# A change to a kernel

A Trainium2 kernel in raw Bass. Each change is traced through the code before it is run; then its result is given, and at the end why.

## The inputs

From the reference program:

~~~python
D_MODEL = 1024
BATCH = 1
SEQ = 512
DEPTH = 1
CHUNK = 64
N_LEFT_CHUNKS = 8
BAND = (N_LEFT_CHUNKS + 1) * CHUNK
A_HEADS = 8
A_HEAD_DIM = 64
A_WIDTH = A_HEADS * A_HEAD_DIM
REL_CLIP = 256
B_HEADS = 8
B_HEAD_DIM = 64
B_WIDTH = B_HEADS * B_HEAD_DIM
IDX_HEADS = 8
IDX_DIM = 32
TOPK_MAX = 256
Q_BLOCK = 128
ROPE_THETA = 500000.0
ROT_DIM_B = B_HEAD_DIM // 4
ROT_DIM_IDX = IDX_DIM // 4
EPS = 1e-6
NEG = -1e30
SPLIT_SIZES = (
    A_WIDTH, A_WIDTH, A_WIDTH, A_WIDTH,
    B_WIDTH, B_HEAD_DIM, B_HEAD_DIM, B_WIDTH,
    IDX_HEADS * IDX_DIM, IDX_DIM, IDX_HEADS,
    D_MODEL, D_MODEL,
)
IN_WIDTH = sum(SPLIT_SIZES)
DEPTH_2 = 2
N_MIXERS = 2
N_A_LAYERS = (DEPTH_2 + 1) // 2
N_B_LAYERS = DEPTH_2 // 2
HG_HEADS = 6
HG_KDIM = 128
HG_VDIM = 128
HG_CHUNK = 64
HG_F = HG_HEADS * HG_KDIM
HG_V = HG_HEADS * HG_VDIM
MLA_HEADS = 6
MLA_Q_LORA = 384
MLA_KV_LORA = 256
MLA_NOPE = 128
MLA_ROPE = 64
MLA_QK = MLA_NOPE + MLA_ROPE
MLA_VDIM = 128
ROPE_THETA_2 = 10000.0
MIX_W = 768
def setup_inputs(seed=0):
    out = dict(first_inputs(seed))
    for name, value in second_inputs(seed + 1).items():
        if name != "x":
            out[name + "_2"] = value
    return out
def setup_inputs(seed=0):
    import zlib
    import numpy as np
    out = dict(_drawn_inputs(seed))
    spreads = {}
    factors = {'norm_gain': 3.452,
     'b_merge': 8.0,
     'rel_bias': 5.569,
     'mix_norm_g_2': 3.402,
     'ffn_norm_g_2': 2.84,
     'mem_norm_g_2': 8.0,
     'mem_q_norm_g_2': 8.0,
     'mem_k_norm_g_2': 8.0,
     'conv_b_2': 2.913,
     'hg_lb_logits_2': 2.902,
     'hg_out_norm_g_2': 4.622,
     'mla_qa_norm_g_2': 8.0,
     'mla_kva_norm_g_2': 8.0,
     'mla_q_norm_g_2': 8.0,
     'mla_k_norm_g_2': 8.0}
    for name, (base, spread) in spreads.items():
        noise = np.random.default_rng([zlib.crc32(name.encode()), seed]).standard_normal(out[name].shape)
        drawn = base * np.exp(spread * noise) if base else spread * noise
        out[name] = __import__('jax').numpy.asarray(drawn.astype(out[name].dtype))
    for name, factor in factors.items():
        out[name] = (out[name] * factor).astype(out[name].dtype)
    return out
~~~

## The kernel

This version passes the check below. Parts that the changes do not touch are left out, as marked.

~~~python
import itertools
from contextlib import ExitStack
import numpy as np
import concourse.bass as bass
from concourse import mybir
F32 = mybir.dt.float32
F32R = mybir.dt.float32r
I32 = mybir.dt.int32
I8 = mybir.dt.int8
ALU = mybir.AluOpType
ACT = mybir.ActivationFunctionType
P = 128
TOK = 512
# ... lines 14 to 22 left out
DH = 64
# ... lines 24 to 33 left out
SLAB = 1024
COLS = {}
def _col(name, n):
    COLS[name] = (sum(c for _, c in COLS.values()), n)
# ... lines 38 to 44 stand in the diff
class Job:
    def __init__(self, slabs, banks, kts, empties):
        self.slabs, self.banks, self.kts, self.empties = slabs, banks, kts, empties
        self.done = slabs[-1] + 1
    def bank(self, t=0):
        return PLACE[self.banks[t]]
def plan_stream():
    jobs, emptied, place, before, n, u, at_ = {}, [], [], [], 0, 0, 0
    count = {"act": 0, "dve": 0}
    latest = {}
    def add(name, nslab, nbank, kts, who, among=(0, 1, 2, 3)):
        nonlocal n, u, at_
        jobs[name] = Job(list(range(n, n + nslab)), list(range(u, u + nbank)), kts, who)
        n += nslab
        for _ in range(nbank):
            count[who] += 1
            emptied.append((who, count[who]))
            b = among[at_ % len(among)]
            at_ = at_ % len(among) + 1
# ... lines 64 to 77 left out
    at_ = 0
    for k in range(KD):
        add(f"za{k}", 1, 1, KD, "act", (2, 4))
    at_ = 0
# ... lines 82 to 99 left out
    at_ = 0
# ... lines 101 to 104 left out
    at_ = 0
# ... lines 106 to 114 left out
    assert at_ % 4 == 0
# ... lines 116 to 129 left out
    at_ = 0
    add("uv1", 1, NT, 2, "act", (4, 3, 0, 1))
    at_ = 0
# ... lines 133 to 156 left out
HEADS, GROUPS = plan_heads()
# ... lines 158 to 174 left out
def build(nc, stream, xt_in, memt_in, pars, convp, consts, rope_tabs, toep, masks8, resets, cz_in, pos_in, out):
    with ExitStack() as ctx:
        BASE = 16512
        KB = 1024
        def at(name, shape, kb, dt=F32):
            return nc.alloc_sbuf_tensor_at(name, shape, dt, offset=BASE + int(kb * KB))
        def bank(name):
            return ctx.enter_context(nc.psum_tensor(name, [P, TOK], F32))
        def sem(name):
            return ctx.enter_context(nc.semaphore(name))
# ... lines 185 to 190 left out
        CONST = at("CONST", [P, 7, P], 80)
        IDENT, ONES, BONES, ROTB, ROTI, ROTM, CHB = (CONST[:, i, :] for i in range(7))
# ... lines 193 to 201 left out
        TMP = at("TMP", [P, 2, TOK], 110)
        ST = at("ST", [P, 32], 114)
        NR = at("NR", [P, NT, 1], 114.25)
        HR = at("HR", [P, 2, 24, 1], 114.375)
        KS = at("KS", [P, 1, NT], 114.625)
        MX8 = at("MX8", [P, 8], 114.75)
        A0 = 115
# ... lines 209 to 222 left out
        VB = at("VB", [P, NT, DH], A0 + 64)
# ... lines 224 to 242 left out
        HB = at("HB", [P, HG, TOK], A0 + 0)
# ... lines 244 to 248 left out
        MSK = at("MSK", [P, 7 * DH + P], A0 + 72, I8)
        MSKI = at("MSKI", [P, 7 * DH + P], A0 + 76, I32)
# ... lines 251 to 261 left out
        QR = at("QR", [P, 3, TOK], A0 + 32)
# ... lines 263 to 267 left out
        ANG = at("ANG", [P, 3, TOK], A0 + 0)
        RQM = at("RQM", [P, 16], 114.6875)
        MS = at("MS", [P, 48], 114.8125)
        VAR, EPSV, VKV2, ROOTS, IVAR, EPSQ, EPSM, VSCALE = (MS[:, a:b] for a, b in (
            (0, 4), (4, 8), (8, 16), (16, 24), (24, 28), (28, 32), (32, 36), (36, 40)))
        CKH = at("CKH", [P, 2, TOK], A0 + 72, F32R)
        CKL = at("CKL", [P, 2, TOK], A0 + 76, F32R)
# ... lines 275 to 280 stand in the diff
        def keys_and_queries(h, m):
            return bass.AP(tensor=HKQ[:, h, :].tensor, offset=TOK * h,
                           ap=[[2 * HG * TOK, P], [2 * m, TOK // (2 * m)], [HG * TOK + m, 2], [1, m]])
        DBS = ctx.enter_context(nc.psum_tensor("DB", [P, 4, TOK], F32))
        SC = [bank(f"SC{i}") for i in range(2)]
        TB = bank("TB")
        OB = bank("OB")
        DB = [DBS[:, i, :] for i in range(4)] + [TB[:, :]]
        RB = [TB, OB]
        RH = [RS, SB[:, 1, :]]
        LOGIT = (SC[0], SC[1], TB, OB)
        RELU = (SB[:, 0, :], SB[:, 1, :], PB[:, 0, :], PB[:, 1, :])
        SUMS_AT = {"mk": (SC[0], 0), "qm0": (SC[0], 16), "hoa": (TB, 16), "hob": (TB, 32), "hoc": (TB, 40),
                   "qm1": (OB, 12), "qn": (SC[0], 28), "kn": (SC[0], 52)}
# ... lines 295 to 306 left out
        def col(name, i=0):
            c = COLS[name][0] + i
            return PAR[:, c:c + 1]
# ... lines 310 to 343 left out
        lat_ss = sem("lat_ss")
# ... lines 345 to 355 left out
        root_sq = sem("root_sq")
        sum_made = sem("sum_made")
        x_back = sem("x_back")
# ... lines 359 to 364 stand in the diff
        iacc_done = sem("iacc_done")
        qk_done = sem("qk_done")
        bm_done = sem("bm_done")
# ... lines 368 to 378 left out
        hs_sq = sem("hs_sq")
# ... lines 380 to 398 left out
        sin_done = sem("sin_done")
        sin_neg = sem("sin_neg")
        dve_chain = sem("dve_chain")
        act_chain = sem("act_chain")
        arena_free = sem("arena_free")
        gain_done = sem("gain_done")
# ... lines 405 to 423 left out
        def steps_a():
            for p in range(4):
                for i in range(NT):
                    for e in range(2):
                        r = slice(DH * e, DH * e + DH)
                        w = P * (i + 1)
                        h = 2 * p + e
                        yield dict(qk=[(QA[r, p, P * i:P * i + P], KA[r, p, 0:w])], w=w,
                                   bias=TP[:, p % 2, e, TOK - w:TOK],
                                   v=[VA[:, s, DH * h:DH * h + DH] for s in range(i + 1)],
                                   bank=OUT2[p % 2], o=OUT2[p % 2][r, P * i:P * i + P], first=(i == 0 and e == 0), last=(i == NT - 1 and e == 1),
                                   kind="a", grp=p)
        def steps_b():
            for p in range(4):
                for i in range(NT):
                    for e in range(2):
                        r = slice(DH * e, DH * e + DH)
# ... lines 441 to 590 left out
        def _(pe):
            mm = nc.tensor.matmul
# ... lines 593 to 644 left out
            def token_tiles(name, hi, lo, n, tiles=NT, xready=None):
                job = JOBS[name]
                per = job.kts // len(job.slabs)
                for j, sl in enumerate(job.slabs):
                    s = sl % SPLIT
                    for kk in range(per):
# ... lines 651 to 657 left out
                        for t in range(tiles):
# ... lines 659 to 662 left out
                            mm(o, hi(k)[:, ts], WH[:, s, c], start=(k == 0), stop=False)
                            mm(o, lo(k)[:, ts], WH[:, s, c], start=False, stop=False)
                            last = mm(o, hi(k)[:, ts], WL[:, s, c], start=False, stop=(k == job.kts - 1))
# ... lines 666 to 672 left out
            def sum_cols(o, sq, mat, start=True, stop=True, step=None):
                m, nt = mat.shape[-1], sq.shape[-1] // P
                for t in range(nt):
                    c = t * (step or m)
                    last = mm(o[:, c:c + m], sq[:, P * t:P * t + P], mat, start=start and t == 0,
                              stop=stop and t == nt - 1)
                return last
            def spread(o, src):
                for t in range(src.shape[-1] // P):
                    last = nc.tensor.transpose(o[:, P * t:P * t + P], src[:, P * t:P * t + P], IDENT)
                return last
            def norm_sum(q, n=TOK):
                pe.wait_ge(acc_done, ACC[q] + (KD - 1 if q in SQB else 1))
                if q == 3:
                    sum_cols(SC[0][:, 4:8], TMP[:, 1, 0:n], ONES[:, 0:1]).then_inc(ss_done, 1)
                else:
                    sum_cols(SC[0], PB[:, 0 if q in SQB else 2, 0:n], ONES[:, 0:1]).then_inc(ss_done, 1)
            def norm_spread(q, n=TOK):
                pe.wait_ge(rs_ready, rooted(q) + 1)
                if q == 3:
                    spread(OB, TMP[:, 0, 0:n]).then_inc(rs_spread, 1)
                else:
                    spread(SC[1], RS[:, 0:n]).then_inc(rs_spread, 1)
            def attention(seg, banks_read, beside=None, pieces=lambda k: 2 * (k >= 2), third=(), turned=()):
# ... lines 697 to 699 left out
                for k in range(n + 3):
                    if k < n:
# ... lines 702 to 708 left out
                        for a in range(len(pair[0]["qk"])):
                            for s in pair:
                                if s["kind"] == "m1" and s is pair[1]:
                                    pe.wait_ge(qk_done, s["g"])
                                last = mm(s["score"][:, 0:s["w"]], *s["qk"][a], start=(a == 0), stop=(a == len(s["qk"]) - 1))
                                if a == len(s["qk"]) - 1:
                                    last.then_inc(qk_done, 1)
                    for _ in range(pieces(k) if beside is not None else 0):
                        next(beside, None)
                    if k >= 3:
# ... lines 719 to 724 left out
                        for t in range(nv):
                            for e, s in enumerate(pair):
                                last = mm(s["o"], s["v"][t], pt[:, e, P * t:P * t + P], start=(t == 0), stop=(t == nv - 1))
                        last.then_inc(pv_done, 1)
                    if 2 <= k < n + 2:
# ... lines 730 to 733 left out
                        for wait in turned if k == 2 else ():
# ... lines 735 to 737 left out
                            for t in range(s["w"] // P):
                                last = nc.tensor.transpose(tb[:, e, P * t:P * t + P], PROB[s["g"] % 4][:, P * t:P * t + P], IDENT)
                        last.then_inc(tr_done, 1)
# ... lines 741 to 748 stand in the diff
                q0, names, m, nt = GROUPS[group]
                bank_, c0 = SUMS_AT[group]
                idxs = HEADS[names[a]][1]
                c = c0 + m * nt * a
                o, idx = bank_[:, c:c + m * nt], idxs[part]
                mat = BONES[:, 0:P:DH] if m == 2 else ONES[:, 0:1]
                sq = (TMP[:, int(names[a][2]) % 2, :] if group[:2] == "ho" else square_at(idx))[:, 0:P * nt]
                pe.wait_ge(hs_sq, idx + 1)
                if group == "qn":
                    o = bank_[:, c0 + 8 * (a // 2) + (a % 2) * (part == 0):c0 + 8 * (a // 2) + 8]
                    mat = BONES[:, 0:P:DH] if part else mat
                    sum_cols(o, sq, mat, part == 1 and a == 0, part == 0 and a == MLH - 1, 2).then_inc(hs_ss, 1)
                else:
                    sum_cols(o, sq, mat, part == 0, part == len(idxs) - 1).then_inc(hs_ss, 1)
            def head_spread(name, bank_=None):
                q = spread_of(name)
                pe.wait_ge(hs_bc, q + 1)
                if name[:2] == "kn":
                    pe.wait_ge(*((gain_done, 1) if name in ("kn0", "kn1") else (hs_done, HEADS[name][0] - 1)))
                group = name[:2] if name[:2] in GROUPS else name[:3] if name[:3] in GROUPS else name
                n = TOK if group[:2] == "ho" else P * GROUPS[group][3]
                src = HB[:, int(name[2]), :] if group[:2] == "ho" else RH[q % 2]
                if group == "mk":
                    c = slice(MEM * (q % 2), MEM * (q % 2) + MEM)
                    bank_, src = (SC[1], OB)[q // 2][:, c], RH[q // 2][:, c]
                spread(bank_ if bank_ is not None else (SC[1], OB)[q % 2], src[:, 0:n]).then_inc(hs_rb, 1)
            pe.wait_ge(zeros_set, 1)
            for _ in range(5):
                mm(OB[:, :], PT[:, 0, 0:P], PT[:, 0, :], start=True, stop=True)
# ... lines 778 to 781 left out
            pe.wait_ge(*emptied("vbiw"))
# ... lines 783 to 789 left out
            rotate(0, ROTI, IQ[:, 0, :], emptied("iq0"))
            rotate(1, ROTI, IQ[:, 1, :], emptied("iq1"))
            feature_job("qa0", xh, xl)
            rotate(2, ROTI, IK[:, :], emptied("ikb"))
            rotate(3, ROTB, KBT[:, :], emptied("ikb"))
# ... lines 795 to 797 left out
            pe.wait_ge(roped, 4)
            for i in range(1, NT):
                for four in range(IDXH // 4):
                    if n:
                        pe.wait_ge(irelu_done, n)
                    for h in range(4):
                        r = slice(IDXD * h, IDXD * h + IDXD)
                        mm(LOGIT[h][:, 0:P * (i + 1)], IQ[r, four, P * i:P * i + P], IK[r, 0:P * (i + 1)],
# ... lines 806 to 809 left out
            for g in ("qb", "ga", "gb"):
                for k in range(4):
                    feature_job(f"{g}{k}", xh, xl)
                    turned = {("ga", 2): 0, ("ga", 3): 1, ("gb", 0): 2, ("gb", 1): 3}.get((g, k))
                    if turned is not None:
                        rotate(4 + turned, ROTB, QB[:, turned, :], emptied(f"qb{turned}"))
            pe.wait_ge(irelu_done, n)
            pe.wait_ge(*emptied("ka3", dve_emptied))
            pe.wait_ge(*emptied("va"))
            gates = itertools.chain(*(feature_tiles(k, xh, xl) for k in [f"za{k}" for k in range(KD)] + ["zb0"]))
            attention(segments["ab"], [], gates, lambda k: 2 if k < 32 else 1, turned=[emptied("gb3"), (roped, 8)])
# ... lines 821 to 912 left out
            def output_spread(a):
                pe.wait_ge(*((ho_out, 4), (ho_out, 5), emptied("hg4", dve_emptied), (lv_cp, 59), (lv_cp, 60), (ho_out, 6))[a])
# ... lines 915 to 920 left out
            for h in range(HG):
                tiles = GATE_AT.get(h, [1, 2, 3, 4, 5, 7, 7, 8])
                for l in range(10):
                    if l:
                        level(h, l)
                    if h and l == 6:
                        if h == 1:
                            pe.wait_ge(*emptied("hg0", dve_emptied))
# ... lines 929 to 962 left out
            def tail(l, hi, lo, ni, inputs, jobs=range(KD)):
                for k in jobs:
                    feature_job(f"wo{l}{k}", hi, lo, inputs=inputs if k == 0 else None)
                feature_job(f"ua{l}_0", xh, xl, inputs=lambda j: emptied(f"wo{l}{j}", dve_emptied))
# ... lines 967 to 975 left out
                with pe.Fori(1, FF // 2) as it:
                    for j in range(4):
# ... lines 978 to 980 left out
                        for k in range(KD):
                            c = slice(P * k, P * k + P)
                            o = DB[j][:, :]
                            mm(o, WH[:, s, c], xh(k), start=(k == 0), stop=False)
                            mm(o, WH[:, s, c], xl(k), start=False, stop=False)
                            last = mm(o, WL[:, s, c], xh(k), start=False, stop=(k == KD - 1))
# ... lines 987 to 990 left out
                with pe.Fori(0, KD // 4) as it:
                    for j in range(4):
                        pe.wait_ge(dve_emptied, it * 4 + (d0 + j))
                        o = DB[j][:, :]
                        for k in range(FF):
# ... lines 996 to 1001 left out
                            mm(o, WH[:, s, c], GH[:, k, :], start=(k == 0), stop=False)
                            mm(o, WH[:, s, c], GL[:, k, :], start=False, stop=False)
                            last = mm(o, WL[:, s, c], GH[:, k, :], start=False, stop=(k == FF - 1))
# ... lines 1005 to 1009 left out
            feature_job("ckv0", xh, xl, inputs=lambda j: emptied(f"dn0{j}", dve_emptied))
# ... lines 1011 to 1016 left out
            pe.wait_ge(kpe_sq, 1)
            sum_cols(SC[0][:, 76:80], PB[:, 2, :], BONES[:, 0:1]).then_inc(kpe_ss, 1)
            for k in range(1, 3):
# ... lines 1020 to 1027 stand in the diff
            cq, ckv = (lambda j: CQH[:, j, :], lambda j: CQL[:, j, :]), (lambda j: CKH[:, j, :], lambda j: CKL[:, j, :])
            pe.wait_ge(*emptied("ckv1", dve_emptied))
            packed_job("ukn0", [ckv] * 4)
            pe.wait_ge(lat_acc, 2)
# ... lines 1032 to 1038 stand in the diff
            pe.wait_ge(*emptied("cq2", dve_emptied))
# ... lines 1040 to 1060 stand in the diff
            pe.drain().then_inc(arena_free, 1)
            for k in range(2, 4):
                head_sum("qn", k)
            for k in range(4, 6):
                head_spread(f"kn{k}")
            token_job("uv0", *ckv, 384)
            for k in range(4, 6):
                head_sum("qn", k)
            values = token_tiles("uv1", *ckv, 384)
            next(values)
            pe.wait_ge(roped, 12)
# ... lines 1072 to 1078 left out
            attention(segments["lm"], [emptied("uv0")], itertools.chain(values, output),
                      lambda k: 1 if k == 0 else 2 * (k > n), [(qn_sum, 1), (hs_done, HEADS["kn5"][0] + 1)], [emptied("uv1")])
# ... lines 1081 to 1084 left out
        def _(act):
            A = nc.scalar.activation
            split_next = [0]
            def high(n, turn=0, turns=0):
                if n >= SPLIT:
                    act.wait_ge(slab_used, turn * turns + (n - SPLIT + 1))
                act.wait_ge(raw_in[n % RING], turn * (16 * turns // RING) + 16 * (n // RING + 1))
# ... lines 1092 to 1103 left out
            def evac(name, dst, func=ACT.Copy, t=0, width=TOK, **kw):
                job_ready(name)
                A(dst, DB[JOBS[name].bank(t)][:, 0:width], func, **kw).then_inc(act_emptied, 1)
            def norm_squares(ni, src, ready, n=TOK, tiles=range(KD)):
                for k in tiles:
                    ready(k)
                    if k >= 3:
                        act.wait_ge(acc_done, ACC[ni] + k - 2)
                    A(SQ[:, k % 2, 0:n] if k else PB[:, 0, 0:n], src(k), ACT.Square).then_inc(sq_done, 1)
            def norm_std(ni, n=TOK):
# ... lines 1114 to 1116 left out
                if ni == 3:
                    act.wait_ge(root_sq, 1)
                    A(ST[:, 12:16], ST[:, 4:8], ACT.Sqrt, scale=1.0 / D, bias=col("eps")).then_inc(std_done, 1)
                    return
                A(NR[:, 0:n // P, 0], SC[0][:, 0:n // P], ACT.Sqrt, scale=1.0 / D, bias=col("eps")).then_inc(std_done, 1)
            def late_tile(k, dk, b, gain, final=None):
                act.wait_ge(sum_made, k + 1)
                A(flat(XH[:, dk, :]), DB[b][:, :], ACT.Identity, scale=gain)
                A(SQ[:, b % 2, :], DB[b][:, :], ACT.Square)
                if final is not None:
                    A(PB[:, b % 2, :], DB[b][:, :], ACT.Square, scale=final)
                    A(flat(X[:, dk, :]), DB[b][:, :], ACT.Identity, scale=final).then_inc(x_back, 1)
                    return
                A(flat(X[:, dk, :]), DB[b][:, :], ACT.Copy).then_inc(x_back, 1)
            def head_square(idx, src, n=TOK):
# ... lines 1132 to 1137 left out
                A(square_at(idx)[:, 0:n], src, ACT.Square).then_inc(hs_sq, 1)
            def group_std(group, scale, eps):
# ... lines 1140 to 1145 left out
                A(HR[:, g % 2, 0:n, 0], bank_[:, c:c + n], ACT.Sqrt, scale=scale,
                  bias=col("eps", eps)).then_inc(hs_std, len(names))
# ... lines 1148 to 1185 left out
            for k in range(KD):
                act.wait_ge(x_in[k], 16)
                A(XH[:, k, :], X[:, k, :], ACT.Identity, scale=col("norm_gain", k)).then_inc(xh_done, 1)
# ... lines 1189 to 1199 left out
            turned = TB[:, :].rearrange("p (t n) -> p t n", n=P)
# ... lines 1201 to 1228 left out
            act.wait_ge(roped, 4)
# ... lines 1230 to 1235 left out
            for t in range(NT):
                A(VA[:, t, :], DB[JOBS["va"].bank(t)][:, :], ACT.Identity, scale=NR[:, t, :]).then_inc(act_emptied, 1)
# ... lines 1238 to 1249 left out
            def next_bias(s):
                done, at_ = divmod(s["g"] // 2 - 5, 4)
# ... lines 1252 to 1274 left out
            for k in range(KD):
                for a in range(3 * k, min(3 * k + 3, 2 * KD)):
                    l, j = a // KD, a % KD
                    A(MXH[:, j, MEM * l:MEM * l + MEM], memory(j), ACT.Identity, scale=col(f"mem{l}", j)).then_inc(xh_done, 1)
# ... lines 1279 to 1310 left out
            for k in range(HG):
# ... lines 1312 to 1318 left out
                A(HK[:, k, :], b[:, :], ACT.Sigmoid, scale=-1.0).then_inc(act_emptied, 1)
            for k in range(HG):
                act.wait_ge(act_emptied, EMPTIED[JOBS[f"hf{k}"].banks[0]][1])
                A(HB[:, k, :], HB[:, k, :], ACT.Ln, scale=LBC[:, 30 + k:31 + k], bias=LBC[:, 24 + k:25 + k]).then_inc(hf_ln, 1)
# ... lines 1323 to 1330 left out
            def values(k, tiles=range(NT)):
                for t in tiles:
                    A(HV[:, t, 384 * k:384 * k + 384], DB[JOBS[f"hv{k}"].bank(t)][:, 0:384], ACT.Identity,
                      scale=ST[:, 24 + t:25 + t]).then_inc(act_emptied, 1)
# ... lines 1335 to 1363 left out
            def square(use, src):
                if use >= 2:
                    act.wait_ge(hs_ss, HEADS[f"ho{use - 2}"][1][0] + 1)
                A(TMP[:, use % 2, :], src, ACT.Square).then_inc(hs_sq, 1)
# ... lines 1368 to 1370 left out
            def gate_tanh(h):
                act.wait_ge(rscaled, 2 * HG + h + 1)
                A(HGT[:, h, :], DB[JOBS[f"hg{h}"].bank()], ACT.Tanh, scale=0.5).then_inc(hg_tanh, 1)
# ... lines 1374 to 1408 left out
            def tail(l, ni):
                for k in range(KD):
                    split_past(f"wo{l}{k}")
                    late_tile(LATE[ni] + k, k, JOBS[f"wo{l}{k}"].bank(), col(f"ffn{l}", k))
# ... lines 1413 to 1415 left out
                with act.Fori(0, FF // 2) as it:
                    for jj in range(2):
                        for e, dst in ((0, SB), (1, PB)):
# ... lines 1419 to 1424 left out
                            A(dst[:, jj, :], DB[j][:, :], ACT.Identity, scale=w[:, 4 * e + 2:4 * e + 3],
# ... lines 1426 to 1439 left out
            def latent_high(name, hi, gain, sq):
                job_ready(name)
                A(hi, DB[JOBS[name].bank()], ACT.Identity, scale=gain)
                A(sq, DB[JOBS[name].bank()], ACT.Square).then_inc(lat_sq, 1)
            def evacuated(name, t=0):
                act.wait_ge(act_emptied, EMPTIED[JOBS[name].banks[t]][1])
            act.wait_ge(acc_done, ACC[5] + 1)
            for k in range(2):
                latent_high(f"ckv{k}", CKH[:, k, :], col("kva", k), SQ[:, k, :])
            job_ready("kpe")
            act.wait_ge(ss_done, 6)
# ... lines 1451 to 1457 stand in the diff
            act.wait_ge(kv_var, 1)
            A(ROOTS, VKV2, ACT.Sqrt).then_inc(kv_std, 1)
            act.wait_ge(lat_acc, 1)
            latent_high("cq2", CQH[:, 2, :], col("qa", 2), SQ[:, 1, :])
            for h in range(4):
                evac("ukn0", KN[:, h, :], t=h)
            evacuated("ukn0", 3)
            for h in range(4):
                head_square(HEADS[f"kn{h}"][1][0], KN[:, h, :])
            for h in range(4, 6):
                evac("ukn1", KN[:, h, :], t=h - 4)
            evacuated("ukn1", 1)
            evac("qm10", QM1[:, 0, :])
            for h in range(4, 6):
                head_square(HEADS[f"kn{h}"][1][0], KN[:, h, :])
            evac("qm11", QM1[:, 1, :])
# ... lines 1474 to 1479 stand in the diff
                    act.wait_ge(hs_rb, q - 1)
                    A(RH[q % 2].rearrange("p (t n) -> p t n", n=P) if q % 2 else RS[:, :].rearrange("p (t n) -> p t n", n=P),
                      HR[:, GROUPS["kn"][0] % 2, NT * h:NT * h + NT, :].broadcast_to([P, NT, P]), ACT.Copy).then_inc(hs_bc, 1)
            for k in range(3):
                job_ready(f"uqr{k // 2}")
# ... lines 1485 to 1490 stand in the diff
            act.wait_ge(qm_sum, 2)
            A(RQM[:, :], RQM[:, :], ACT.Sqrt).then_inc(hs_std, MLH + 2)
            act.wait_ge(kn_root, 1)
            act.wait_ge(kv_spread, 1)
            key_factors(0, 1)
            for k in range(3):
                for t in range(2):
                    evac(f"uqn{k}", QN[:, 2 * k + t, :], t=t)
                evacuated(f"uqn{k}", 1)
                for h in (2 * k, 2 * k + 1):
                    head_square(HEADS[f"qn{h}"][1][0], QN[:, h, :])
# ... lines 1502 to 1504 left out
            def head_values(k):
                act.wait_ge(slab_used, JOBS[f"uv{k}"].done)
                for t in range(NT):
                    A(MV[:, t, 384 * k:384 * k + 384], DB[JOBS[f"uv{k}"].bank(t)][:, 0:384], ACT.Identity,
                      scale=VSCALE[:, t:t + 1]).then_inc(act_emptied, 1)
            head_values(0)
            split_past("uv0")
            qn = HR[:, GROUPS["qn"][0] % 2, 0:24, 0]
            act.wait_ge(qn_sum, 1)
            A(qn, qn, ACT.Sqrt).then_inc(hs_std, MLH)
            def last_values(s):
                if s is segments["lm"][0][1]:
                    head_values(1)
                if s is segments["lm"][2][1]:
# ... lines 1519 to 1522 left out
        def _(dve):
            V = nc.vector
            chain = [0]
            def link(ins):
                chain[0] += 1
                ins.then_inc(dve_chain, 1)
                dve.wait_ge(dve_chain, chain[0])
# ... lines 1530 to 1545 left out
            def first_out(name, dst, scale=1.0):
                dve.wait_ge(slab_used, JOBS[name].done)
                V.scalar_tensor_tensor(dst, DB[JOBS[name].bank()], scale, ROOT0[:, :], ALU.mult, ALU.mult).then_inc(dve_emptied, 1)
            def split_out(hi, lo, src, signal=None):
                link(V.tensor_copy(hi, src))
                last = V.tensor_tensor(lo, src, hi.bitcast(F32), ALU.subtract)
                if signal is None:
# ... lines 1553 to 1563 stand in the diff
                dve.wait_ge(x_back, k + 1)
                V.scalar_tensor_tensor(flat(XL[:, dk, :]), DB[b], gain, flat(XH[:, dk, :]).bitcast(F32), ALU.mult, ALU.subtract
                                       ).then_inc(dve_emptied, 1)
# ... lines 1567 to 1576 left out
            def head_copy(group, a, dst):
# ... lines 1578 to 1580 left out
                V.tensor_copy(dst[:, 0:P * nt].rearrange("p (t n) -> p t n", n=P // m),
# ... lines 1582 to 1588 left out
            def group_out(s):
                dve.wait_ge(pv_done, s["g"] // 2 + 1)
                p, src = s["grp"], s["bank"][:, :]
                if s["kind"] in "ab":
                    gate, hi, lo = (GA, YAH, YAL) if s["kind"] == "a" else (GB, YBH, YBL)
                    t = p
                    link(V.tensor_tensor(TMP[:, 0, :], src, gate[:, p, :], ALU.mult))
                    src = TMP[:, 0, :]
# ... lines 1597 to 1599 left out
                else:
                    t = p + 6 * (s["kind"] == "m1")
                    dve.wait_ge(o_high, LATENT_OUT[t] - 10)
                    V.tensor_tensor(YL1[:, t, :], src, YH1[:, t, :].bitcast(F32), ALU.subtract).then_inc(o_out, 1)
                    return
                link(V.tensor_copy(hi[:, t, :], src))
                yield
                low = YLM[:, p, :] if s["kind"] == "m0" else lo[:, t, :]
                V.tensor_tensor(low, src, hi[:, t, :].bitcast(F32), ALU.subtract).then_inc(o_out, 1)
                if src is not s["bank"]:
                    dve.wait_ge(o_out, s["group"] + 1)
            def attention(seg, beside=None, keep=False, between=None):
# ... lines 1612 to 1621 left out
                for k in range(n + 4):
                    for _ in range(4 if beside is not None and k >= 2 else 0):
# ... lines 1624 to 1626 left out
                    if k < n:
                        for s in seg[k]:
# ... lines 1629 to 1635 left out
                            last = V.tensor_tensor_reduce(out=SHIFT[g % 4][:, 0:s["w"]], in0=s["score"][:, 0:s["w"]], in1=s["bias"],
                                                          scale=-1.0, scalar=3.0e38, op0=ALU.add, op1=ALU.min, accum_out=least)
# ... lines 1638 to 1641 left out
                            V.scalar_tensor_tensor(least, least, -1.0, s["both"], ALU.mult, ALU.mult).then_inc(bm_done, 2)
# ... lines 1643 to 1687 left out
            link(V.tensor_tensor(GAINQK, col("qn"), col("kn"), ALU.mult))
# ... lines 1689 to 1746 left out
            for k in range(KD):
# ... lines 1748 to 1751 left out
                V.tensor_tensor(TMP[:, 0, :], DB[j.bank()][:, :], ZA[:, k, :], ALU.mult).then_inc(dve_emptied, 1)
                dve.wait_ge(act_emptied, EMPTIED[JOBS[f"zb{k}"].banks[0]][1])
                V.tensor_tensor(TMP[:, 1, :], DB[j.bank(1)][:, :], SQ[:, k % 2, :], ALU.mult).then_inc(dve_emptied, 1)
# ... lines 1755 to 1784 left out
            V.tensor_copy(TMP[:, 1, :], OB[:, :]).then_inc(acc_done, 1)
# ... lines 1786 to 1799 left out
            for src, dst in ((24, RS), (20, TMP[:, 0, :])):
                V.tensor_copy(dst[:, 0:TOK].rearrange("p (t n) -> p t n", n=P),
                              ST[:, src:src + 4].rearrange("p (t o) -> p t o", o=1).broadcast_to([P, NT, P])).then_inc(rs_ready, 1)
# ... lines 1803 to 1895 left out
            def place(h, l):
# ... lines 1897 to 1905 left out
                if l < 7:
                    m = LEVELS[l]
                    V.copy_predicated(PT[:, h % 2, :].rearrange("p (t n s m) -> p t n s m", t=NT, s=2, m=m)[:, :, :, 1, :],
                                      MSK[:, DH * l:DH * l + DH].rearrange("p (t n m) -> p t n m", t=1, m=m
                                                                           ).broadcast_to([P, NT, DH // m, m]),
                                      s[:, 0:DH * NT].rearrange("p (t n m) -> p t n m", t=NT, m=m)).then_inc(lv_cp, 1)
# ... lines 1912 to 1968 left out
            def tail(l, ni, gain):
# ... lines 1970 to 1984 left out
                with dve.Fori(0, FF // 2) as it:
                    for jj in range(2):
# ... lines 1987 to 2001 left out
                        V.tensor_tensor(TMP[:, jj, :], PT[:, jj, :], PB[:, jj, :], ALU.mult).then_inc(cv_g, 1)
# ... lines 2003 to 2005 left out
                        V.tensor_copy(gh, TMP[:, jj, :]).then_inc(dve_chain, 1)
                        dve.wait_ge(dve_chain, it * 6 + (c0 + 3 * jj + 3))
                        V.tensor_tensor(gl, TMP[:, jj, :], gh.bitcast(F32), ALU.subtract).then_inc(g_done, 1)
# ... lines 2009 to 2029 left out
            def angle(i):
                dst, quarter = ANG[:, 2 * i, :], 0.25 * i
                link(V.tensor_scalar(turns, ang, float(1 / (2 * np.pi)), quarter, ALU.mult, ALU.add))
                link(V.tensor_scalar(turns, turns, ROUND, ROUND, ALU.add, ALU.subtract))
                link(V.scalar_tensor_tensor(dst, turns, -TURN[0], ang, ALU.mult, ALU.add))
                link(V.scalar_tensor_tensor(dst, turns, -TURN[1], dst, ALU.mult, ALU.add))
                link(V.scalar_tensor_tensor(dst, turns, -TURN[2], dst, ALU.mult, ALU.add))
                link(V.tensor_scalar(dst, dst, float(2 * np.pi * quarter), HALFTURN, ALU.add, ALU.min))
                V.tensor_scalar(dst, dst, -HALFTURN, None, ALU.max).then_inc(ang_done, 1)
# ... lines 2039 to 2041 left out
            link(V.tensor_scalar(EPSM, VAR, DH * EPS, None, ALU.mult))
            link(V.reciprocal(IVAR, VAR))
            latent_low("ckv0", CKL[:, 0, :], CKH[:, 0, :], col("kva", 0), 1)
            turns, ang = ANG[:, 1, :], PT[:, 1, :]
            dve.wait_ge(pos_ready, 16)
            link(V.tensor_copy(PT[:, 0, :], POSI[:, :]))
            link(V.tensor_scalar(ang, PT[:, 0, :], col("inv"), None, ALU.mult))
            angle(0)
            latent_low("ckv1", CKL[:, 1, :], CKH[:, 1, :], col("kva", 1), 2)
# ... lines 2051 to 2053 left out
            V.tensor_scalar(KPR[:, :], DB[JOBS["kpe"].bank()], col("kn", 1), None, ALU.mult).then_inc(dve_emptied, 1)
# ... lines 2055 to 2057 left out
            latent_low("cq0", CQL[:, 0, :], CQH[:, 0, :], col("qa", 0), 3)
# ... lines 2059 to 2062 left out
            latent_low("cq1", CQL[:, 1, :], CQH[:, 1, :], col("qa", 1), 4)
# ... lines 2064 to 2068 left out
            latent_low("cq2", CQL[:, 2, :], CQH[:, 2, :], col("qa", 2), 5)
# ... lines 2070 to 2072 left out
            link(V.tensor_scalar(EPSQ, EPSQ, 192 * EPS, None, ALU.mult))
            dve.wait_ge(kv_spread, 1)
            dve.wait_ge(dve_emptied, EMPTIED[JOBS["kpe"].banks[0]][1])
# ... lines 2076 to 2082 stand in the diff
            V.tensor_tensor(kn.rearrange("p (h t) -> p h t", t=NT), SC[0][:, c:c + 24].rearrange("p (h t) -> p h t", t=NT),
                            KS[:, :, :].broadcast_to([P, MLH, NT]), ALU.add).then_inc(kn_sum, 1)
# ... lines 2085 to 2099 stand in the diff
            qn, c = HR[:, GROUPS["qn"][0] % 2, 0:24, 0], SUMS_AT["qn"][1]
            V.tensor_tensor(qn.rearrange("p (k t e) -> p k t e", k=3, e=2),
                            SC[0][:, c:c + 24].rearrange("p (k t e) -> p k t e", k=3, e=2),
                            EPSQ.rearrange("p (k t e) -> p k t e", k=1, e=1).broadcast_to([P, 3, NT, 2]), ALU.add
                            ).then_inc(qn_sum, 1)
            dve.wait_ge(hs_std, HEADS["qn5"][0] + 1)
            link(V.reciprocal(qn, qn))
            link(V.tensor_scalar(qn, qn, -1.0, None, ALU.mult))
            attention(segments["lm"])
            tail(1, 6, "ffn1")
def host_layout(inputs):
# ... lines 2111 to 2115 left out
    stream = np.zeros((NSLAB, P, SLAB), np.float32)
# ... lines 2117 to 2134 left out
    feature("vbiw", np.concatenate([vb, iw, np.zeros((D, P - DH - IDXH), np.float32)], 1))
    feature("iq0", c(iq, 0))
    feature("iq1", c(iq, 1))
    feature("ikb", np.concatenate([kb, ik, np.zeros((D, P - DH - IDXD), np.float32)], 1))
# ... lines 2139 to 2173 left out
    uqr = [uq[:, 2 * k:2 * k + 2, P:].reshape(384, P) for k in range(3)]
    for k in range(3):
        packed(f"uqn{k}", [uq[:, h, :P] for h in (2 * k, 2 * k + 1)])
    packed("uqr0", uqr[:2])
    packed("uqr1", uqr[2:])
# ... lines 2179 to 2182 left out
    def cols(v):
        return v.reshape(-1, P).T
    inv_m = (np.float32(10000.0) ** (-np.arange(32, dtype=np.float32) / np.float32(32))).astype(np.float32)
    pars = np.zeros((P, NCOL), np.float32)
    qn, kn = f["mla_q_norm_g_2"][0], f["mla_k_norm_g_2"][0]
    for name, v in (("norm_gain", cols(f["norm_gain"][0])), ("final_gain", cols(f["final_norm_gain"])),
                    ("mix0", cols(f["mix_norm_g_2"][0])), ("mix1", cols(f["mix_norm_g_2"][1])),
                    ("ffn0", cols(f["ffn_norm_g_2"][0])), ("ffn1", cols(f["ffn_norm_g_2"][1])),
                    ("mem0", cols(f["mem_norm_g_2"][0])), ("mem1", cols(f["mem_norm_g_2"][1])),
                    ("bm0", cols(f["b_merge"][0, 0])), ("bm1", cols(f["b_merge"][0, 1])),
                    ("mq0", cols(np.tile(f["mem_q_norm_g_2"][0], 2))), ("mq1", cols(np.tile(f["mem_q_norm_g_2"][1], 2))),
                    ("mk0", cols(np.tile(f["mem_k_norm_g_2"][0], 2))), ("mk1", cols(np.tile(f["mem_k_norm_g_2"][1], 2))),
                    ("lb", cols(f["hg_lb_logits_2"])), ("onorm", cols(f["hg_out_norm_g_2"][0])),
                    ("qa", cols(f["mla_qa_norm_g_2"][0])), ("kva", cols(f["mla_kva_norm_g_2"][0])),
# ... lines 2197 to 2202 stand in the diff
    for l in range(2):
        for half in range(2):
            for tap in range(3):
                convp[:, l, :, 4 * half + tap] = cols(f["conv_w_2"][l, tap, 2816 * half:2816 * half + 2816])
            convp[:, l, :, 4 * half + 3] = cols(f["conv_b_2"][l, 2816 * half:2816 * half + 2816])
    def rotation(head, rot):
        m, half = np.zeros((P, P), np.float32), rot // 2
# ... lines 2210 to 2215 left out
    chb = np.where((part < CHUNK) & (free >= CHUNK), np.float32(NEG), np.float32(0))
    consts = np.stack([np.eye(P, dtype=np.float32), np.ones((P, P), np.float32),
                       (part // DH == free // DH).astype(np.float32), rotation(DH, 16), rotation(IDXD, 8),
                       rotation(DH, 64), chb], 1).astype(np.float32)
    def rope_table(head, rot):
        half = rot // 2
        inv = (np.float32(500000.0) ** (-np.arange(half, dtype=np.float32) / np.float32(half))).astype(np.float32)
        ang = (np.arange(TOK, dtype=np.float32)[None, :] * inv[:, None]).astype(np.float64)
        c_, s_ = np.ones((P, TOK), np.float32), np.zeros((P, TOK), np.float32)
        for b in range(0, P, head):
            for a in range(2):
                c_[b + half * a:b + half * a + half] = np.cos(ang)
                s_[b + half * a:b + half * a + half] = np.sin(ang)
        return c_, s_
    rope_tabs = np.stack([*rope_table(IDXD, 8), *rope_table(DH, 16)])
    c_ = np.arange(TOK)[None, :]
    at_ = 256 + np.minimum(part - c_ + TOK - P, 256)
    toep = f["rel_bias"][0][:, at_].reshape(4, 2, P, TOK).transpose(0, 2, 1, 3).copy()
# ... lines 2234 to 2237 left out
    resets = np.tile((np.arange(TOK) % P != 0).astype(np.float32), (P, 1))
    cz = np.where(c_ - (TOK - P) <= part, np.float32(0), np.float32(NEG)).astype(np.float32)
    xt = np.ascontiguousarray(f["x"][0].T).reshape(KD, P, TOK)
    memt = np.ascontiguousarray(f["mem_2"][0].T.reshape(KD, P, MEM).transpose(1, 0, 2))
    return dict(stream=stream, xt=xt, memt=memt, pars=pars, convp=convp, consts=consts, rope=rope_tabs,
# ... lines 2243 to 2257 left out
~~~

## The check

Each version is built for the chip and then run in the instruction-level simulator with its race detector on. The run must end, and the outputs must be finite and agree with the reference within bounds. A version can fail by a data race, a semaphore race, a deadlock, NaN or inf, wrong values, a read of memory that it has not written, or a refusal by the build. The simulator fills memory that was never written with NaN and refuses most reads of bytes that still belong to an earlier tile.

## Change 1, to the kernel above

~~~diff
--- before.py
+++ after.py
@@ -38,7 +38,7 @@
 for _name, _n in (("norm_gain", KD), ("final_gain", KD), ("mix0", KD), ("mix1", KD), ("ffn0", KD),
                   ("ffn1", KD), ("mem0", KD), ("mem1", KD), ("bm0", KD), ("bm1", KD), ("mq0", 1),
                   ("mq1", 1), ("mk0", 1), ("mk1", 1), ("lb", 3 * HG), ("onorm", 1), ("qa", 3),
-                  ("kva", 2), ("qn", 2), ("kn", 2), ("inv", 1), ("eps", 3)):
+                  ("kva", 2), ("qn", 2), ("kn", 2), ("inv", 1), ("turn", 1), ("eps", 3)):
     _col(_name, _n)
 NCOL = sum(c for _, c in COLS.values())
 GATE_BANK = [4, 1, 0, 1, 0, 1]
@@ -275,6 +275,8 @@
         COSM = at("COSM", [P, TOK], A0 + 80)
         SINM = at("SINM", [P, TOK], A0 + 82)
         POSI = at("POSI", [P, TOK], A0 + 84, I32)
+        KPRT = at("KPRT", [P, TOK], A0 + 62)
+        QRT = at("QRT", [P, 3, TOK], A0 + 64)
         KPR = at("KPR", [P, TOK], A0 + 60)
         YLM = at("YLM", [P, 2, TOK], A0 + 68, F32R)
         HALF = [slice(0, DH), slice(DH, P)]
@@ -359,6 +361,8 @@
         squared = sem("squared")
         scaled = sem("scaled")
         rot_done = sem("rot_done")
+        kp_turned = sem("kp_turned")
+        qr_turned = sem("qr_turned")
         roped = sem("roped")
         ilog_done = sem("ilog_done")
         irelu_done = sem("irelu_done")
@@ -741,8 +745,8 @@
             def rotate(r, mat, src, ready):
                 pe.wait_ge(*ready)
                 if r >= 2:
-                    pe.wait_ge(roped, r - 1 if r < 8 else r)
-                mm(RB[r % 2 if r < 8 else 0][:, :], mat, src, start=True, stop=True).then_inc(rot_done, 1)
+                    pe.wait_ge(roped, r - 1)
+                mm(RB[r % 2][:, :], mat, src, start=True, stop=True).then_inc(rot_done, 1)
             def emptied(name, by=act_emptied):
                 return by, EMPTIED[JOBS[name].banks[-1]][1]
             def head_sum(group, a, part=0):
@@ -1020,8 +1024,6 @@
                 feature_job(f"cq{k}", xh, xl)
             pe.wait_ge(kv_bc, 1)
             spread(SC[1], RS[:, :]).then_inc(kv_spread, 1)
-            def turn(k):
-                rotate(9 + k, ROTM, QR[:, k, :], emptied(f"uqr{k // 2}"))
             def key_sums(*heads):
                 for h in heads:
                     head_sum("kn", h)
@@ -1032,7 +1034,6 @@
             sum_cols(OB[:, 8:12], PB[:, 0, :], ONES[:, 0:1]).then_inc(lat_ss, 1)
             packed_job("ukn1", [ckv] * 2)
             feature_job("qm10", xh, xl)
-            rotate(8, ROTM, KPR[:, :], (gain_done, 1))
             key_sums(0, 1)
             feature_job("qm11", xh, xl)
             key_sums(2, 3)
@@ -1040,21 +1041,19 @@
             packed_job("uqr0", [cq] * 2)
             key_sums(4, 5)
             packed_job("uqr1", [cq])
+            pe.wait_ge(gain_done, 1)
             for k in range(2):
                 head_sum("qm1", k)
-            turn(0)
             packed_job("uqn0", [cq] * 2)
             pe.wait_ge(kn_sum, 1)
             for k in range(3):
                 head_sum("qn", 2 * k, 1)
-            turn(1)
             pe.wait_ge(qm_sum, 2)
             for k in range(2):
                 head_spread(f"kn{k}")
             packed_job("uqn1", [cq] * 2)
             for k in range(2):
                 head_sum("qn", k)
-            turn(2)
             for k in range(2, 4):
                 head_spread(f"kn{k}")
             packed_job("uqn2", [cq] * 2)
@@ -1451,7 +1450,7 @@
             A(PB[:, 2, :], DB[JOBS["kpe"].bank()], ACT.Square).then_inc(kpe_sq, 1)
             for k, t in enumerate((SINM, COSM)):
                 act.wait_ge(ang_done, k + 1)
-                A(t[:, :], ANG[:, 2 * k, :], ACT.Sin).then_inc(sin_done, 1)
+                A(t[:, :], ANG[:, 2 * k, :], ACT.Sin, scale=1.0 if k else col("turn")).then_inc(sin_done, 1)
             act.wait_ge(sin_done, 2)
             for k in range(2):
                 latent_high(f"cq{k}", CQH[:, k, :], col("qa", k), PB[:, k, :])
@@ -1474,6 +1473,10 @@
             evacuated("qm11")
             for k in range(2):
                 head_square(HEADS[f"qm1{k}"][1][0], QM1[:, k, :])
+            def turn_halves(dst, src, signal):
+                for h in range(P // DH):
+                    for to, at_ in ((DH * h, DH * h + 32), (DH * h + 32, DH * h)):
+                        act.dma_start(dst[to:to + 32], src[at_:at_ + 32]).then_inc(signal, 16)
             def key_factors(*heads):
                 for h in heads:
                     q = spread_of(f"kn{h}")
@@ -1485,6 +1488,11 @@
                 b = DB[JOBS[f"uqr{k // 2}"].bank(k % 2)]
                 head_square(HEADS[f"qn{2 * k}"][1][1], b[:, :])
                 A(QR[:, k, :], b[:, :], ACT.Identity, scale=col("qn", 1)).then_inc(act_emptied, 1)
+                if k == 0:
+                    act.wait_ge(gain_done, 1)
+                    turn_halves(KPRT, KPR, kp_turned)
+            evacuated("uqr1")
+            turn_halves(QRT, QR, qr_turned)
             kn = HR[:, GROUPS["kn"][0] % 2, 0:24, 0]
             act.wait_ge(kn_sum, 1)
             A(kn, kn, ACT.Sqrt, scale=1.0 / 192).then_inc(kn_std, 1)
@@ -1553,11 +1561,11 @@
                     link(last)
                 else:
                     last.then_inc(signal, 1)
-            def rope(r, x, cos, sin):
-                dve.wait_ge(rot_done, r + 1)
+            def rope(r, x, cos, sin, turned=None, ready=None):
+                dve.wait_ge(*(ready or (rot_done, r + 1)))
                 if r:
                     dve.wait_ge(roped, r)
-                link(V.tensor_tensor(TMP[:, 0, :], RB[r % 2 if r < 8 else 0][:, :], sin, ALU.mult))
+                link(V.tensor_tensor(TMP[:, 0, :], RB[r % 2][:, :] if turned is None else turned, sin, ALU.mult))
                 link(V.tensor_tensor(x, x, cos, ALU.mult))
                 V.tensor_tensor(x, x, TMP[:, 0, :], ALU.add).then_inc(roped, 1)
             def late_low(k, dk, b, gain, sums=((SC[1], SQ),)):
@@ -2076,7 +2084,7 @@
             V.tensor_tensor(KPR[:, :], KPR[:, :], SC[1][:, :], ALU.mult).then_inc(gain_done, 1)
             dve.wait_ge(sin_done, 2)
             dve.wait_ge(gain_done, 1)
-            rope(8, KPR[:, :], COSM[:, :], SINM[:, :])
+            rope(8, KPR[:, :], COSM[:, :], SINM[:, :], KPRT[:, :], (kp_turned, 16 * 4))
             dve.wait_ge(roped, 9)
             dve.wait_ge(hs_ss, HEADS["kn5"][1][0] + 1)
             kn, c = HR[:, GROUPS["kn"][0] % 2, 0:24, 0], SUMS_AT["kn"][1]
@@ -2085,15 +2093,15 @@
             query_sums("qm1")
             dve.wait_ge(kn_std, 1)
             V.reciprocal(kn, kn).then_inc(kn_root, 1)
-            rope(9, QR[:, 0, :], COSM[:, :], SINM[:, :])
+            rope(9, QR[:, 0, :], COSM[:, :], SINM[:, :], QRT[:, 0, :], (qr_turned, 16 * 4))
             def keys(*heads):
                 for h in heads:
                     r, half = head_root(f"kn{h}"), HALF[h % 2]
                     link(V.scalar_tensor_tensor(KN[:, h, :], KN[:, h, :], GAINQK, r, ALU.mult, ALU.mult))
                     V.tensor_tensor(KR[half, h // 2, :], KPR[half, :], r[half], ALU.mult).then_inc(hs_done, 1)
-            rope(10, QR[:, 1, :], COSM[:, :], SINM[:, :])
+            rope(10, QR[:, 1, :], COSM[:, :], SINM[:, :], QRT[:, 1, :], (qr_turned, 16 * 4))
             keys(0, 1)
-            rope(11, QR[:, 2, :], COSM[:, :], SINM[:, :])
+            rope(11, QR[:, 2, :], COSM[:, :], SINM[:, :], QRT[:, 2, :], (qr_turned, 16 * 4))
             keys(2, 3, 4, 5)
             query_roots("qm1")
             dve.wait_ge(hs_ss, max(HEADS[f"qn{h}"][1][0] for h in range(MLH)) + 1)
@@ -2197,6 +2205,7 @@
                     ("qn", cols(np.concatenate([qn[:P], qn[P:], qn[P:]]))),
                     ("kn", cols(np.concatenate([kn[:P], kn[P:], kn[P:]]))),
                     ("inv", cols(np.tile(inv_m, 4))),
+                    ("turn", cols(np.tile(np.repeat(np.array([-1, 1], np.float32), 32), 2))),
                     ("eps", np.tile(np.array([EPS, DH * EPS, 192 * EPS], np.float32), (P, 1)))):
         pars[:, COLS[name][0]:COLS[name][0] + COLS[name][1]] = v
     convp = np.zeros((P, 2, FF, 8), np.float32)
~~~

### Trace

1. Hunks in order.
 - COLS: new column "turn", so NCOL grows by one and "eps" moves by one.
 - SBUF: KPRT at A0+62 (2 KiB) and QRT at A0+64 (6 KiB).
 - Semaphores: kp_turned and qr_turned.
 - PE: `rotate` loses its r>=8 case; `turn` and rotations 8 to 11 go; `pe.wait_ge(gain_done, 1)` is placed before the qm1 sums.
 - ACT: SINM gets `scale=col("turn")`; eight DMAs through `turn_halves`.
 - DVE: `rope` takes `turned` and `ready`; ropes 8 to 11 read KPRT or QRT instead of TB.
 - Host: values of "turn".

2. Column layout. Sum with KD=8: ten groups of 8 give 80, four mq/mk give 84, lb 18 gives 102, then onorm 103, qa 106, kva 108, qn 110, kn 112, inv 113, eps 116. It becomes 117, so 464 bytes grow to 468. PAR's address is left out; growth is 4 bytes. The name order in `pars` does not matter because the fill goes by COLS, and `col("eps", i)` follows the same table. Every "turn" row is filled: repeat gives 64 values, tile 2 gives 128, one column.

3. Does the arithmetic stay the same? Old: x·cos + (ROTM x)·sin, with half = 32 in each 64-row head. New: `turn_halves` runs h=0: 0←32, 32←0; h=1: 64←96, 96←64. That is the swap without sign. The sign is in SINM: rows 0–31 hold sin(−a), 32–63 sin(a), and again for 64–127. So the first half gets x1·cos − x2·sin and the second x2·cos + x1·sin, the rotate-half form. The body of `rotation` is left out, but its `half = rot // 2` agrees. The Sin argument is clamped to ±HALFTURN symmetrically, so the negated one stays in range. k=0 is SINM, k=1 is COSM with scale 1.0. SINM's printed uses are ropes 8 to 11 only. A [P,1] scale is legal on ScalarE.

4. KPRT: who writes KPR before the DMA reads it? DVE's `V.tensor_tensor(KPR, KPR, SC[1]).then_inc(gain_done, 1)`; ACT does `act.wait_ge(gain_done, 1)` and then issues four DMAs, each +16. Rope 8 waits `(kp_turned, 64)` before reading KPRT and before overwriting KPR in place. The total of all increments is 64, so no partial arrival of several DMAs can satisfy it; the Trainium skill's DMA page states that only the full count means landed. Both directions are ordered.

5. QRT: QR[:, k] is written by ACT with act_emptied. uqr0 has banks k=0,1; uqr1 one bank, k=2. `evacuated("uqr1")` waits the count of the last of these, on one FIFO engine, so all three slices are complete before the DMAs. `dst[to:to+32]` covers [32, 3, 512]; the four cover all partitions. Ropes 9, 10 and 11 each wait 64, so in-place writes to QR follow the DMA's reads. Operands start at partition 0 in SBUF with equal quadrants.

6. Overlap: QRT spans A0+64 to 70, YLM 68 to 72, so QRT[:,2] shares bytes with YLM[:,0]. QRT[:,2] is last read by rope 11's linked multiply. YLM's printed writer is DVE in `group_out`, only for kind `m0`, the first memory attention, earlier on the same engine than the ropes. Likely closed. KPRT 62–64 and QRT 64–68 against other arena names: the lines placing QN, KN, KR, MV, CQH and others are left out. Printed ones, KPR 60–62, CKH 72, QR 32–38, leave a gap there; VB at 64 belongs to the first layer. Nothing printed collides.

7. Does DVE stalling on ACT make a cycle? Rope 8 needs ACT past `job_ready("uqr0")` and past gain_done. gain_done needs lat_ss and kv_spread; the old PE waited for it before qm11, so nothing later on PE feeds it. uqr0 on PE precedes key_sums(4,5), and DVE already waited for kn5's sum right after rope 8, so DVE owes nothing to uqr0. head_square's hidden wait can at most ask for earlier sums; the qm1 sums come on PE before `pe.wait_ge(kn_sum, 1)`. Then kn_sum fires, PE sums the qn rope parts, ACT goes through k=1,2, qr_turned comes without any wait on rope 9. kn_std follows the DMAs on ACT and needs only kn_sum. The new PE wait on gain_done also depends on nothing behind it. No cycle.

8. Removed PE waits. Rotation 8 held key_sums(0,1) behind gain_done. Could those writes to SC[0] now meet DVE's read of the kpe sums at SC[0][76:80]? Two engines' accesses to the same bank and quadrant at once raise a collision by the Trainium skill's PSUM page. The read is in left-out DVE lines ahead of gain_done. PE still has `pe.wait_ge(lat_acc, 2)` before it. Between `latent_low("cq2", ...)` and the EPSQ scaling only three lines are hidden, where the EPSQ read must also stand, so the kpe read may well be earlier than lat_acc 2, but the increment line is not printed. Left as the residual risk.

9. OB: lat_ss writes OB[:,8:12], DVE reads it for EPSQ before gain_done. The qm1 sums write OB from column 12; the moved `pe.wait_ge(gain_done, 1)` stands directly before them. Ordered. SC[1]: `head_spread` for kn0 and kn1 has its own gain_done wait. OB for kn spread: `pe.wait_ge(qm_sum, 2)` precedes. SC[0] for qn: kn_sum precedes.

10. Waits on roped 9, 10, 11 lost on PE guarded TB between rotations; TB now has no rope writer there. Attention still has `pe.wait_ge(roped, 12)`, and ropes still increment 12 in all. In `rope`, r<8 keeps RB[r % 2], and rotations below 8 keep `roped, r - 1`.

11. Weighing: no certain fault. Remaining possibilities, in order, are a hidden occupant of A0+62..68 and the SC[0] bank race of step 8. The riskiest new access is the DMA read of QR against in-place rope writes, closed by `(qr_turned, 16 * 4)` and `evacuated("uqr1")`. The forecast is that the version passes.

Verdict before the run: it passes the check (chance of passing: 77 in 100).

### Result

The version passed the check. It also gave the right result on a Trainium2 chip.

## Why change 1 passed

A near version failed with a data race:

~~~text
PsumBankConflict: PSUM bank conflict (core 0): PE WRITE(OB) and the earlier DVE READ(OB) both use PSUM bank 7, partitions 0-31, and nothing orders them: the earlier instruction is DVE instruction #1204 and engine PE is only synchronized with DVE instructions through #1203.
[cut]
~~~

From that version to this one:

~~~diff
--- before.py
+++ after.py
@@ -1042,4 +1042,5 @@
             key_sums(4, 5)
             packed_job("uqr1", [cq])
+            pe.wait_ge(gain_done, 1)
             for k in range(2):
                 head_sum("qm1", k)
~~~

The bank at which the near version breaks is OB. `sum_cols(OB[:, 8:12], PB[:, 0, :], ONES[:, 0:1])` leaves the latent sums there for DVE, and `head_sum("qm1", k)` then writes the same bank from column 12. The PSUM page's rule decides: two engines must be ordered per bank and quadrant, and disjoint columns do not help.

Before the change, `rotate(8, ROTM, KPR[:, :], (gain_done, 1))` made PE wait on DVE ahead of those sums. The change deletes that rotation and puts `pe.wait_ge(gain_done, 1)` directly before the loop. DVE's queue is FIFO, and its read of OB (lines left out) evidently precedes the KPR multiply that increments `gain_done`.

The near version differs only by this wait. The checker then reported PE WRITE(OB) against DVE READ(OB) in bank 7, with PE synchronized only through DVE #1203 and the read being #1204. The message as printed gives no columns or source lines; the pair is likely the first qm1 sum against the read of the latent sums.

The new DMAs hold as well: `evacuated("uqr1")` and the `gain_done` wait on ACT put them behind the writes of QR and KPR, and the full count `16 * 4` puts the ropes behind them.

The trace in hindsight. The forecast was right. Step 9 decided it: it names OB columns 8:12 and 12 onward and the wait "directly before them", which is exactly what the near version lacks. 

Step 9's place for the DVE read of OB, step 6's free arena bytes and step 8's order of the kpe read rested on left-out lines. The pass leaves no such collision reported by the checker, so step 8's doubt over SC[0] and step 6's hidden occupant are settled for the simulator. Step 11 ranked the DMA read of QR as the riskiest access, while the near run shows that OB hung on a single added wait.

To carry over. When a matmul is removed from a queue, list what its wait also ordered for later instructions there, and check each later PSUM write by bank against other engines' reads, even at disjoint columns.
